# A change to a kernel

A Trainium2 kernel in raw Bass. Each change is traced through the code before it is run; then its result is given, and at the end why.

## The inputs

From the reference program:

~~~python
D_MODEL = 1024
BATCH = 1
SEQ = 512
DEPTH = 1
DEC_BATCH = 1
DEC_SEQ = 1024
PAST_LEN = 128
D_MIX = D_MODEL
A_WIDTH = D_MIX // 2
B_WIDTH = D_MIX - A_WIDTH
CHUNK = 128
A_HEADS = 4
A_HEAD_DIM = A_WIDTH // A_HEADS
POOL_WINDOWS = (2, 4, 8, 16)
B_GROUPS = len(POOL_WINDOWS)
B_GROUP_DIM = B_WIDTH // B_GROUPS
N_GROUPS = 4
EXPERTS_PER_GROUP = 8
N_EXPERTS = N_GROUPS * EXPERTS_PER_GROUP
TOP_K = 2
D_EXPERT = D_MODEL // 2
ROW_BLOCK = 128
N_MOD = 6
LN_EPS = 1e-5
ALPHA = (2.0 * DEPTH) ** 0.25
BETA = (8.0 * DEPTH) ** -0.25
kernel_name = "hybrid_sgu_pool_hmoe_encoder"
_drawn_inputs = setup_inputs
def setup_inputs(seed: int = 0) -> dict:
    key = jax.random.key(seed)
    ks = jax.random.split(key, 26)
    L = DEPTH
    def nrm(k, shape, s):
        return jax.random.normal(k, shape, jnp.float32) * s
    return {
        "x_prompt": nrm(ks[0], (BATCH, SEQ, D_MODEL), 1.0),
        "x_sample": nrm(ks[1], (DEC_BATCH, DEC_SEQ, D_MODEL), 1.0),
        "c_prompt": nrm(ks[2], (BATCH, D_MODEL), 1.0),
        "c_sample": nrm(ks[3], (DEC_BATCH, D_MODEL), 1.0),
        "w_ada": nrm(ks[4], (L, D_MODEL, N_MOD * D_MODEL), D_MODEL ** -0.5),
        "b_ada": nrm(ks[5], (L, N_MOD * D_MODEL), 0.02),
        "w_in": nrm(ks[6], (L, D_MODEL, 2 * A_WIDTH + B_WIDTH), D_MODEL ** -0.5),
        "v_norm_g": 1.0 + nrm(ks[7], (L, A_WIDTH), 0.02),
        "v_norm_b": nrm(ks[8], (L, A_WIDTH), 0.02),
        "w_spatial": nrm(ks[9], (L, A_HEADS, CHUNK, CHUNK), CHUNK ** -0.5),
        "b_spatial": 1.0 + nrm(ks[10], (L, A_HEADS, CHUNK), 0.1),
        "w_pool": nrm(ks[11], (L, B_GROUPS, B_GROUP_DIM, B_GROUP_DIM), B_GROUP_DIM ** -0.5),
        "pool_scale": 1.0 + nrm(ks[12], (L, B_WIDTH), 0.1),
        "w_out": nrm(ks[13], (L, D_MIX, D_MODEL), BETA * D_MIX ** -0.5),
        "ln1_g": 1.0 + nrm(ks[14], (L, D_MODEL), 0.02),
        "ln1_b": nrm(ks[15], (L, D_MODEL), 0.02),
        "w_route_group": nrm(ks[16], (L, D_MODEL, N_GROUPS), D_MODEL ** -0.5),
        "b_route_group": nrm(ks[17], (L, N_GROUPS), 0.01),
        "w_route_expert": nrm(ks[18], (L, D_MODEL, N_EXPERTS), D_MODEL ** -0.5),
        "b_route_expert": nrm(ks[19], (L, N_GROUPS, EXPERTS_PER_GROUP), 0.01),
        "w_gate_up": nrm(ks[20], (L, N_EXPERTS, D_MODEL, 2 * D_EXPERT), D_MODEL ** -0.5),
        "w_down": nrm(ks[21], (L, N_EXPERTS, D_EXPERT, D_MODEL), BETA * D_EXPERT ** -0.5),
        "ln2_g": 1.0 + nrm(ks[22], (L, D_MODEL), 0.02),
        "ln2_b": nrm(ks[23], (L, D_MODEL), 0.02),
    }
def setup_inputs(seed=0):
    import zlib
    import numpy as np
    out = dict(_drawn_inputs(seed))
    spreads = {}
    factors = {'v_norm_g': 5.944,
     'v_norm_b': 8.0,
     'b_route_group': 20.694,
     'b_route_expert': 13.566,
     'ln2_g': 7.961,
     'ln2_b': 8.214,
     'b_spatial': 3.036,
     'pool_scale': 2.76}
    for name, (base, spread) in spreads.items():
        noise = np.random.default_rng([zlib.crc32(name.encode()), seed]).standard_normal(out[name].shape)
        drawn = base * np.exp(spread * noise) if base else spread * noise
        out[name] = __import__('jax').numpy.asarray(drawn.astype(out[name].dtype))
    for name, factor in factors.items():
        out[name] = (out[name] * factor).astype(out[name].dtype)
    return out
~~~

## The kernel

This version passes the check below. Parts that the changes do not touch are left out, as marked.

~~~python
from contextlib import ExitStack
import concourse.bass as bass
from concourse import mybir
F32 = mybir.dt.float32
F32R = mybir.dt.float32r
I32 = mybir.dt.int32
ACT = mybir.ActivationFunctionType
ALU = mybir.AluOpType
AX = mybir.AxisListType
P = 128
D = 1024
KD = D // P
SEQS = (512, 1024)
T = sum(SEQS)
NT = T // P
SEQ_TILES = ((0, SEQS[0] // P), (SEQS[0] // P, NT))
AW = D // 2
HEADS = 4
# ... lines 19 to 21 left out
NE = NG * EPG
# ... lines 23 to 32 left out
F_SLOTS = 4
F_BANKS = 4
GU_SLOTS = 7
DN_SLOTS = 4
ADA_N = 256
CB = 2 * KD
NCOL = CB + HEADS + len(WINDOWS)
PT = 2 * P
NP = T // PT
FIRST_PAIRS, LAST_PAIRS = (0, 2), (1, 5)
# ... lines 43 to 55 stand in the diff
        self.eng, self.sem, self.carrier, self.base, self.n = eng, sem, carrier, 0, 0
    def done(self, ins):
        ins.then_inc(self.sem, 1)
        self.n += 1
    def sync(self):
        self.eng.wait_ge(self.sem, self.base + self.n)
# ... lines 62 to 71 left out
def encoder(nc, ins, outs):
    ctx = ExitStack()
    with ctx:
        names = []
        def sem(name):
            names.append(name)
            return ctx.enter_context(nc.semaphore(name))
        base = (nc.sbuf_base + 63) // 64 * 64
        top = nc.sbuf_usable_end
        class Region:
            def __init__(self, start):
                self.at = start
            def take(self, name, shape, dt=F32):
                n = 4
                for s in shape[1:]:
                    n *= s
                t = nc.alloc_sbuf_tensor_at(name, list(shape), dt, offset=self.at)
                self.at += (n + 31) // 32 * 32
                assert self.at <= top, (name, self.at - top)
                return t
        KB = 1024
        W0 = base
        Z0 = W0 + 96 * KB
        C0 = Z0 + 48 * KB
        r = Region(W0)
        win_h = r.take("win_h", [P, KD, 3 * AW], F32R)
        win_l = r.take("win_l", [P, KD, 3 * AW], F32R)
# ... lines 99 to 106 left out
        assert r.at <= C0
        gu_l = Region(W0).take("gu_l", [P, GU_SLOTS, 2, D], F32R)
# ... lines 109 to 121 stand in the diff
        ada_l = [Region(Z0 + (32 - 8 * s) * KB).take(f"ada_l{s}", [P, KD, ADA_N], F32R) for s in range(2)]
        ada_raw = [Region(Z0 + (32 - 8 * s) * KB).take(f"ada_raw{s}", [P, KD, ADA_N]) for s in range(2)]
        ada_h = Region(Z0 + 40 * KB).take("ada_h", [P, KD, ADA_N], F32R)
# ... lines 125 to 141 left out
        ident = r.take("ident", [P, P])
        half_neg = r.take("half_neg", [P, 1])
        c_cols = r.take("c_cols", [P, KD, 2])
        late_rows = [Region(TOP0 + KB * s).take(f"late_rows{s}", [4, ADA_N]) for s in range(2)]
        r = Region(C1)
        hT_h, hT_l, h_raw = [], [], []
# ... lines 148 to 151 left out
        XS0 = r.at
        xs = r.take("xs", [P, D])
        V0 = r.at
        v_sb = r.take("v_sb", [P, 2, AW])
        xs_b = Region(V0).take("xs_b", [P, D])
        gated_s = Region(V0).take("gated_s", [P, HEADS, PT])
# ... lines 158 to 168 stand in the diff
        c_hl = r.take("c_hl", [P, KD, 4], F32R)
        pair_sum = r.take("pair_sum", [4, 2])
        col_rows = r.take("col_rows", [NCOL, P])
        cols = r.take("cols", [P, NCOL])
        mod = r.take("mod", [P, 2, CB])
        gain1 = r.take("gain1", [P, 2, KD])
# ... lines 175 to 179 left out
        stat = r.take("stat", [P, 2, 6])
# ... lines 181 to 187 stand in the diff
        z2_h = [r.take(f"z2_h{s}", [P, KD, P], F32R) for s in range(2)]
# ... lines 189 to 199 left out
        tri = r.take("tri", [P, P])
        ones = r.take("ones", [P, P])
# ... lines 202 to 213 left out
        both = r.take("both", [P, NT, NE])
# ... lines 215 to 220 left out
        before = r.take("before", [P, NT + 1, NE])
# ... lines 222 to 265 left out
        ps = [ctx.enter_context(nc.psum_tensor(f"bank{b}", [P, 512], F32)) for b in range(8)]
# ... lines 267 to 272 left out
        def x_rows(q, t):
            return x_in[q][bass.ds((t - SEQ_TILES[q][0]) * P, P), :]
        def bcast(row, n):
            return row.to_broadcast([P, n])
        w_ada = ins["w_ada"][0].rearrange("(k p) n -> p k n", p=P)
        w_in = ins["w_in"][0].rearrange("(k p) n -> p k n", p=P)
# ... lines 279 to 281 left out
        S = {n: sem(n) for n in (
# ... lines 283 to 297 left out
            " y_idx y_scattered"
# ... lines 299 to 305 stand in the diff
        y_loaded = [sem(f"y_loaded{s}") for s in range(F_SLOTS)]
        x1_loaded = [sem(f"x1_loaded{g}") for g in range(NT // 4)]
        dn_loaded = [sem(f"dn_loaded{c}") for c in range(2)]
# ... lines 309 to 314 left out
        def z_cols(pair, s):
            if isinstance(pair, int):
# ... lines 317 to 323 stand in the diff
            return 0 if i in FIRST_PAIRS else -EDGE
        block = ctx.enter_context(nc.Block())
        @block.sync
# ... lines 327 to 395 stand in the diff
            load_x(11)
            for b, made in ((0, "u_made"), (1, "p_made")):
                sp.wait_ge(S[made], 2 * NP)
                for j in range(KD // 2):
                    if b == 1:
                        sp.wait_ge(wout_loaded[j], 16)
                    sp.dma_start(wout_raw[:, 2 * j:2 * j + 2, 2 * b, :], w_out[:, 2 * j:2 * j + 2, b * AW:(b + 1) * AW]).then_inc(wout_loaded[j], 16)
            sp.wait_ge(S["added_l"], 16 * N_LATE)
# ... lines 404 to 440 left out
            def load_gu(e, c):
# ... lines 442 to 445 left out
                src = w_gu[e, :, 2 * c:2 * c + 2, :] if isinstance(e, int) else w_gu[bass.ds(e, 1), :, 2 * c:2 * c + 2, :].rearrange("a p k n -> p (a k) n")
                sp.dma_start(gu_slot(gu_raw, e, c), src).then_inc(gu_loaded[c], 16)
            def load_dn(e, c):
# ... lines 449 to 452 left out
                src = w_dn[e, :, 2 * c:2 * c + 2, :] if isinstance(e, int) else w_dn[bass.ds(e, 1), :, 2 * c:2 * c + 2, :].rearrange("a p k n -> p (a k) n")
# ... lines 454 to 501 left out
        def _(pool):
# ... lines 503 to 505 left out
            nc.gpsimd.affine_select(out=ident[:], in_=ident[:], compare_op=ALU.not_equal, fill=1.0, base=0,
                                    pattern=[[-1, P]], channel_multiplier=1).then_inc(S["ident_made"], 1)
# ... lines 508 to 514 stand in the diff
                nc.gpsimd.tensor_tensor(v_rstd[:], v_mv[:, 1:2], half_neg[:], ALU.pow).then_inc(S["v_rs"], 1)
            def add_low(n):
                c = 2 * D + n * ADA_N
                pool.wait_ge(S["added_h"], 16 * (n + 1))
                nc.gpsimd.dma_start(mod_d[:, c:c + ADA_N], late_rows[n % 2][2:4, :], accum_op=ALU.add).then_inc(S["added_l"], 16)
            def add_rows(i, where):
                if (i, where) in POINTS:
                    n = POINTS.index((i, where))
                    c = 2 * D + n * ADA_N
                    if n >= 1:
                        add_low(n - 1)
# ... lines 526 to 543 stand in the diff
                pool.wait_ge(S["x1_ready"], t + 1)
# ... lines 545 to 627 left out
        def _(act):
            act.wait_ge(S["c_loaded"], 32)
            nc.scalar.activation(c_act[:], c_in[:], ACT.Silu).then_inc(S["c_silu"], 1)
            act.wait_ge(S["cT_made"], 1)
# ... lines 632 to 637 stand in the diff
                                     ps[b][:].rearrange("p (k m) -> p k m", k=4), ACT.Copy).then_inc(S["x0_ready"], 1)
            act.wait_ge(S["colsT_made"], 1)
            nc.scalar.activation(cols[:], ps[7][:, 0:NCOL], ACT.Copy).then_inc(S["cols_ready"], 1)
            def high_h(t):
# ... lines 642 to 685 stand in the diff
            def gelu_v(t):
# ... lines 687 to 690 left out
            def copy_p(i, b):
                act.wait_ge(S["p_made"], 2 * i + b + 1)
                act.wait_ge(S["p_kept"], i)
                nc.scalar.activation(pbuf[:, 2 * b:2 * b + 2, HALO:HALO + PT], ps[2 + b][:].rearrange("p (k m) -> p k m", k=2), ACT.Copy).then_inc(S["p_copied"], 1)
            def high_z(t, s, pair):
                if not (isinstance(t, int) and t < 2):
                    act.wait_ge(S["mix_made"], t - 1)
                nc.scalar.activation(z2_h[s][:], z_cols(pair, s), ACT.Copy).then_inc(S["z2_h_made"], 1)
            def high_wout(b):
# ... lines 700 to 729 stand in the diff
# ... lines 730 to 733 left out
                row_out(i, "p1")
                if i < NP - 1:
# ... lines 736 to 750 stand in the diff
# ... lines 751 to 815 left out
# ... lines 816 to 821 stand in the diff
# ... lines 822 to 862 left out
        def _(dve):
# ... lines 864 to 869 left out
            for g, w in enumerate(WINDOWS):
                st.done(nv.tensor_scalar(edge_w[:, 0, g, :], edge_i[:], float(w // 2), float(w), ALU.add, ALU.min))
                st.done(nv.tensor_scalar(edge_w[:, 1, g, :], edge_i[:], -1.0, float(EDGE + w // 2), ALU.mult, ALU.add))
            st.sync()
            for g, w in enumerate(WINDOWS):
# ... lines 875 to 882 stand in the diff
                st.sync()
            dve.wait_ge(S["ident_made"], 1)
            nv.tensor_tensor(pair_sum[:], ident[0:4, 0:2], ident[0:4, 2:4], ALU.add).then_inc(S["c_low"], 1)
            dve.wait_ge(S["c_ready"], 2)
            nv.tensor_tensor(c_hl[:, :, 2:4], ps[6][:, 0:2 * KD].rearrange("p (s k) -> p k s", s=2),
                             c_hl[:, :, 0:2].bitcast(F32), ALU.subtract).then_inc(S["c_low"], 1)
# ... lines 889 to 917 stand in the diff
                dve.wait_ge(S["xT_made"], t + 1)
                for k in range(KD):
                    last = nv.tensor_scalar(h_raw[t // 2 % 2][:, k, half], ps[6 + k // 4][:, (k % 4) * P:(k % 4 + 1) * P],
                                            gain1[:, q, k:k + 1], mod[:, q, k:k + 1], ALU.mult, ALU.add)
                last.then_inc(S["h_ready"], 1)
# ... lines 923 to 979 left out
            def b_out(i):
                dve.wait_ge(S["b_made"], i + 1)
                for b in range(2):
                    scale = cols[:, CB + HEADS + 2 * b:CB + HEADS + 2 * b + 2, None]
                    src = ps[6 + b][:].rearrange("p (g m) -> p g m", g=2)
# ... lines 985 to 988 left out
            def edge_out(i, bank, n):
                dve.wait_ge(S["fb_made"], n)
                nv.tensor_tensor(z2T[:, i, 4:8, PT - EDGE:PT], ps[bank][:, 0:4 * EDGE].rearrange("p (g m) -> p g m", g=4),
                                 cols[:, CB + HEADS:NCOL, None].to_broadcast([P, 4, EDGE]), ALU.mult).then_inc(S["fb_copied"], 1)
            def low_z(t, s, pair):
                dve.wait_ge(S["z2_h_made"], t + 1)
                nv.tensor_tensor(z2_l[s][:], z_cols(pair, s), z2_h[s][:].bitcast(F32), ALU.subtract).then_inc(S["z2_l_made"], 1)
            def low_wout(b):
                for j in range(KD // 2):
# ... lines 998 to 1016 stand in the diff
                if i - 1 in LAST_PAIRS:
                    edge_out(i - 1, 0, 1)
                low_late(i, "p1")
# ... lines 1020 to 1025 left out
                else:
                    low_z(0, 0, 0)
                    low_z(1, 1, 0)
# ... lines 1029 to 1035 stand in the diff
            b_out(NP - 1)
# ... lines 1037 to 1107 left out
            nv.tensor_tensor(both[:], oh[0][:], oh[1][:], ALU.add).then_inc(S["sel_ready"], 1)
# ... lines 1109 to 1138 left out
            end = cum[k]
# ... lines 1140 to 1144 left out
            for c in range(2):
                step(nv.tensor_tensor(e_t[:], pos[:], oh[c][:], ALU.mult))
                step(nv.tensor_reduce(slot_f[:, c, :], e_t[:], AX.X, ALU.add))
            step(nv.tensor_copy(slot_i[:], slot_f[:]))
            st.done(nv.tensor_scalar(blk_i[:], slot_i[:], 7, None, ALU.logical_shift_right))
# ... lines 1150 to 1156 stand in the diff
                step(nv.tensor_tensor(pick_in[:, c], iota_r[:, None, :].to_broadcast([P, NT, P]),
# ... lines 1158 to 1215 left out
            def f_residual(t):
                q, bank = 0 if t < SEQ_TILES[0][1] else 1, 2 * (t % F_BANKS)
# ... lines 1218 to 1250 left out
        def _(pe):
            mm = nc.tensor.matmul
# ... lines 1253 to 1256 left out
            def transposes(t, banks, x):
                for k in range(KD):
                    last = nc.tensor.transpose(ps[banks + k // 4][:, (k % 4) * P:(k % 4 + 1) * P], x[:, k * P:(k + 1) * P], ident[:])
                last.then_inc(S["xT_made"], 1)
            def chunk(bank, j, part, k, s, start, stop):
                out, c = ps[bank + j // 2][:, j % 2 * PT:(j % 2 + 1) * PT], slice(part * AW + j * P, part * AW + (j + 1) * P)
                mm(out, win_h[:, k, c], hT_h[s][:, k, :], start=start, stop=False)
                mm(out, win_h[:, k, c], hT_l[s][:, k, :], start=False, stop=False)
                return mm(out, win_l[:, k, c], hT_h[s][:, k, :], start=False, stop=stop)
            def v_part(half, k, s, start, stop):
# ... lines 1267 to 1292 stand in the diff
                    last.then_inc(S["late_made"], 1)
# ... lines 1294 to 1331 left out
            nc.tensor.transpose(ps[6][:, 0:2 * KD], c_act[:], ident[0:2 * KD, 0:2 * KD]).then_inc(S["cT_made"], 1)
            pe.wait_ge(S["x_loaded"], 32)
            transposes(0, 0, xs)
            transposes(1, 2, xs_b)
            pe.wait_ge(S["rows_loaded"], 48)
# ... lines 1337 to 1353 stand in the diff
                for j in range(4):
# ... lines 1355 to 1360 stand in the diff
                        last.then_inc(S["v_made"], 1)
                for j in range(4):
# ... lines 1363 to 1371 stand in the diff
                pe.wait_ge(S["hT_l_made"], 2 * i)
                for b in range(2):
# ... lines 1374 to 1376 left out
                    for j in (2 * b, 2 * b + 1):
# ... lines 1378 to 1381 left out
# ... lines 1382 to 1388 stand in the diff
# ... lines 1389 to 1392 left out
                pe.wait_ge(S["late_row"], late_by(i, "u3"))
                for b in range(2):
# ... lines 1395 to 1400 left out
                    if i < NP - 1:
# ... lines 1402 to 1405 left out
                        else:
                            pe.wait_ge(S["h_ready"], t - 2)
                        transposes(t, 6, xs)
                for half in range(2):
                    pe.wait_ge(S["late_row"], late_by(i, ("p1", "p3")[half]))
# ... lines 1411 to 1418 stand in the diff
                    pe.wait_ge(S["h2T_copied"], t)
# ... lines 1420 to 1457 left out
                    route(2 * i + s - 2)
# ... lines 1459 to 1474 stand in the diff
                    last = mm(ps[7][:, 0:3 * TAB], pick_in[:, c, t, :], pick_v[:, c, t].rearrange("p v b -> p (v b)"),
# ... lines 1476 to 1484 left out
            def gate_up(i, e):
# ... lines 1486 to 1488 left out
                for c in range(4):
                    pe.wait_ge(S["gu_split_l"], 4 * e + c + 1)
                    w_h, w_l = gu_slot(gu_h, e, c), gu_slot(gu_l, e, c)
                    for b in range(2):
                        n = slice(512 * b, 512 * (b + 1))
                        for k in range(2):
                            kk = 2 * c + k
# ... lines 1496 to 1504 left out
            def down(i, e):
                pe.wait_ge(S["aT_l_made"], i + 1)
                pe.wait_ge(S["y_ready"], i + 1)
                for c in range(2):
                    pe.wait_ge(S["dn_split_l"], 2 * e + c + 1)
                    w_h, w_l = dn_slot(dn_h, e, c), dn_slot(dn_l, e, c)
                    for b in range(2):
                        n = slice(512 * b, 512 * (b + 1))
                        for k in range(2):
                            kk = 2 * c + k
# ... lines 1515 to 1547 left out
def kernel(**inputs):
# ... lines 1549 to 1553 left out
    for name in INPUTS:
        a = np.ascontiguousarray(inputs[name])
        arrays[f"in_{name}"] = a
        ins[name] = nc.dram_tensor(f"in_{name}", a.shape, mybir.dt.from_np(a.dtype), kind="ExternalInput").ap()
# ... lines 1558 to 1561 left out
~~~

## The check

Each version is built for the chip and then run in the instruction-level simulator with its race detector on. The run must end, and the outputs must be finite and agree with the reference within bounds. A version can fail by a data race, a semaphore race, a deadlock, NaN or inf, wrong values, a read of memory that it has not written, or a refusal by the build. The simulator fills memory that was never written with NaN and refuses most reads of bytes that still belong to an earlier tile. The race detector takes semaphore waits and drains, with what follows from them, as order. Queue order serves between TensorE's matmuls and transposes, except in the row-tile case below; on another engine it does not order a compute instruction's write after an earlier compute instruction's read, whatever the distance. It also counts as data races, when nothing orders them, two engines on one PSUM bank and 32-partition quadrant, reads included; two matmuls from different row tiles of one tiling mode into one bank and quadrant; and two Pool instructions in which different Q7 cores both read or both write the same 16 partitions, the cores being counted from each operand's start partition. A wait on an engine's compute instruction covers its earlier compute instructions. Most reads of SBUF or PSUM bytes last written under another tensor's name are refused, padding included.

## Change 1, to the kernel above

~~~diff
--- before.py
+++ after.py
@@ -43,13 +43,15 @@
 EDGE = 8
 HALO = 16
 PW = HALO + PT + EDGE
-ADA0_SLOTS = 2
-WIN_SLOTS = 4
-POINTS = ((1, "u3"), (1, "p1"), (1, "p3"), (1, "vb"),
-          (2, "u1"), (2, "u3"), (2, "p1"), (2, "p3"), (2, "vb"),
-          (3, "u1"), (3, "p1"), (3, "vb"))
-POINT_BANK = {"u1": 2, "u3": 3, "p1": 4, "p3": 5, "vb": 3}
-POINT_ORDER = ("u1", "u3", "p1", "p3", "vb")
+ADA0_SLOTS = 3
+WIN_SLOTS = 3
+N_OPEN = 2
+POINTS = ((0, "k6"), (0, "k7"),
+          (1, "u1"), (1, "u3"), (1, "p1"), (1, "p3"),
+          (2, "u1"), (2, "u3"), (2, "p1"), (2, "p3"),
+          (3, "u1"), (3, "p1"))
+POINT_BANK = {"k6": 6, "k7": 7, "u1": 2, "u3": 3, "p1": 4, "p3": 5}
+POINT_ORDER = ("k6", "k7", "u1", "u3", "p1", "p3")
 N_LATE = len(POINTS)
 class Steps:
     def __init__(self, eng, sem, carrier):
@@ -109,13 +111,15 @@
         dn_l = Region(W0 + 2 * GU_SLOTS * 2 * D * 4).take("dn_l", [P, DN_SLOTS, 2, D], F32R)
         r = Region(Z0)
         ada0_raw, ada0_h, ada0_l = [], [], []
-        for _ in range(ADA0_SLOTS):
-            ada0_l.append(Region(r.at).take(f"ada0_l{_}", [P, KD, ADA_N], F32R))
-            ada0_raw.append(r.take(f"ada0_raw{_}", [P, KD, ADA_N]))
-            ada0_h.append(r.take(f"ada0_h{_}", [P, KD, ADA_N], F32R))
+        for at in (Z0, Z0 + 16 * KB, C0 + 1312 + 40 * KB):
+            ada0_l.append(Region(at).take(f"ada0_l{len(ada0_l)}", [P, KD, ADA_N], F32R))
+            ada0_raw.append(Region(at).take(f"ada0_raw{len(ada0_raw)}", [P, KD, ADA_N]))
+        for at in (Z0 + 8 * KB, Z0 + 24 * KB):
+            ada0_h.append(Region(at).take(f"ada0_h{len(ada0_h)}", [P, KD, ADA_N], F32R))
+        r = Region(Z0 + 32 * KB)
         win_raw = [r.take(f"win_raw{s}", [P, 3 * AW]) for s in range(2)]
         r = Region(C0 + 1312 + 4 * KD * PT * 2)
-        win_raw += [r.take(f"win_raw{s}", [P, 3 * AW]) for s in (2, 3)]
+        win_raw += [r.take(f"win_raw{s}", [P, 3 * AW]) for s in (2,)]
         sp_l = Region(Z0 + 16 * KB).take("sp_l", [2, AW])
         sp_r = Region(Z0 + 18 * KB).take("sp_r", [2, AW])
         r = Region(Z0 + 24 * KB)
@@ -158,11 +162,12 @@
         PB0 = r.at
         pbuf = r.take("pbuf", [P, len(WINDOWS), PW])
         AB0 = r.at
+        assert PB0 == C0 + 1312 + 40 * KB
         abuf = r.take("abuf", [P, len(WINDOWS), PW])
-        mod_hl = [Region(AB0 + KB * s).take(f"mod_hl{s}", [4, ADA_N]) for s in range(2)]
         SP0 = r.at
         w_spT = r.take("w_spT", [P, HEADS, P])
         s_off = r.take("s_off", [P, HEADS, P])
+        mod_hl = [Region(r.at - 2 * KB + KB * s).take(f"mod_hl{s}", [4, ADA_N]) for s in range(2)]
         w_pool = r.take("w_pool", [P, len(WINDOWS), P])
         c_in = r.take("c_in", [2 * KD, P])
         c_act = r.take("c_act", [2 * KD, P])
@@ -181,7 +186,7 @@
         mv = r.take("mv", [P, 2])
         rstd = r.take("rstd", [P, 1])
         nmr = r.take("nmr", [P, 1])
-        g2_rows = Region(XS0).take("g2_rows", [2, D])
+        g2_rows = Region(Z0 + 8 * KB).take("g2_rows", [2, D])
         assert C1 == C0 + 1312
         assert r.at <= TOP0
         r = Region(C1)
@@ -299,7 +304,7 @@
             " last_loaded y_summed f_gated f_taken f_centre f_squared f_var f_rstd_made f_gained f_ready f_stored"
             " dve_steps pool_steps dve_carrier pool_carrier sp_carrier"
         ).split()}
-        ada_loaded = [sem(f"ada_loaded{s}") for s in range(2)]
+        ada_loaded = [sem(f"ada_loaded{s}") for s in range(ADA0_SLOTS)]
         win_loaded = [sem(f"win_loaded{s}") for s in range(WIN_SLOTS)]
         wout_loaded = [sem(f"wout_loaded{j}") for j in range(KD // 2)]
         gu_loaded = [sem(f"gu_loaded{c}") for c in range(4)]
@@ -317,7 +322,7 @@
                 return z2T[:, pair, :, s * P:(s + 1) * P]
             return z2T[:, bass.ds(pair, 1), :, s * P:(s + 1) * P].rearrange("p a k m -> p (a k) m")
         def late_slot(n):
-            return (n + 1) % 2 if n < 9 else 0
+            return n % 2 if n < N_LATE - 1 else 0
         def late_by(i, where):
             return sum((j, POINT_ORDER.index(w)) <= (i, POINT_ORDER.index(where)) for j, w in POINTS)
         def pooled_from(i):
@@ -327,69 +332,77 @@
         def _(sp):
             sp.dma_start(c_in[0:KD, :], ins["c_prompt"].rearrange("a (k p) -> (a k) p", p=P)).then_inc(S["c_loaded"], 16)
             sp.dma_start(c_in[KD:2 * KD, :], ins["c_sample"].rearrange("a (k p) -> (a k) p", p=P)).then_inc(S["c_loaded"], 16)
+            def load_ada0(k):
+                slot = k % ADA0_SLOTS
+                if k >= ADA0_SLOTS:
+                    sp.wait_ge(S["ada_made"], k - ADA0_SLOTS + 1)
+                for m in range(2):
+                    if k < KD:
+                        c, n = m * D + k * P, P
+                    else:
+                        c, n = 2 * D + (k - KD) * ADA_N + m * P, P
+                    sp.dma_start(ada0_raw[slot][:, :, m * P:(m + 1) * P], w_ada[:, :, c:c + n]).then_inc(ada_loaded[slot], 16)
+            def load_win(k):
+                if k >= WIN_SLOTS:
+                    sp.wait_ge(S["win_l_made"], k - WIN_SLOTS + 1)
+                sp.dma_start(win_raw[k % WIN_SLOTS][:], w_in[:, k, :]).then_inc(win_loaded[k % WIN_SLOTS], 16)
+            load_ada0(0)
             sp.dma_start(xs[:], x_rows(0, 0)).then_inc(S["x_loaded"], 16)
             sp.dma_start(xs_b[:], x_rows(0, 1)).then_inc(S["x_loaded"], 16)
             sp.dma_start(col_rows[0:CB, :], ins["b_ada"].rearrange("a (c p) -> (a c) p", p=P)[0:CB, :]).then_inc(S["rows_loaded"], 16)
             sp.dma_start(col_rows[CB:CB + HEADS, :], ins["v_norm_g"].rearrange("a (c p) -> (a c) p", p=P)).then_inc(S["rows_loaded"], 16)
             sp.dma_start(col_rows[CB + HEADS:NCOL, :], ins["pool_scale"].rearrange("a (c p) -> (a c) p", p=P)).then_inc(S["rows_loaded"], 16)
+            load_win(0)
+            load_ada0(1)
+            load_win(1)
             def load_x(t):
-                sp.wait_ge(S["xT_made"], t)
+                if t >= 4:
+                    sp.wait_ge(S["xT_made"], t)
                 sp.dma_start(xs[:], x_rows(0 if t < SEQ_TILES[0][1] else 1, t)).then_inc(S["x_loaded"], 16)
-            def load_ada0(k):
-                slot = k % ADA0_SLOTS
-                if k >= ADA0_SLOTS:
-                    sp.wait_ge(S["ada_made"], k - ADA0_SLOTS + 1)
-                for m in range(2):
-                    c = m * D + k * P
-                    sp.dma_start(ada0_raw[slot][:, :, m * P:(m + 1) * P], w_ada[:, :, c:c + P]).then_inc(ada_loaded[slot], 16)
             def load_ada(n):
-                slot = late_slot(n)
-                if n >= 2:
-                    sp.wait_ge(S["late_made"], n - 1 if n < 10 else n)
+                if n >= 4:
+                    sp.wait_ge(S["late_made"], n - N_OPEN - (1 if n < N_LATE - 1 else 0))
                 c = 2 * D + n * ADA_N
-                sp.dma_start(ada_raw[slot][:], w_ada[:, :, c:c + ADA_N]).then_inc(ada_loaded[slot], 16)
-            load_ada0(0)
-            load_ada0(1)
-            for k in range(KD):
-                if k >= WIN_SLOTS:
-                    sp.wait_ge(S["win_l_made"], k - WIN_SLOTS + 1)
-                sp.dma_start(win_raw[k % WIN_SLOTS][:], w_in[:, k, :]).then_inc(win_loaded[k % WIN_SLOTS], 16)
-                if k + 2 < KD:
-                    load_ada0(k + 2)
-                if k == 1:
+                sp.dma_start(ada_raw[late_slot(n)][:], w_ada[:, :, c:c + ADA_N]).then_inc(ada_loaded[late_slot(n)], 16)
+            sp.wait_ge(S["xT_made"], 1)
+            sp.dma_start(xs[:], x_rows(0, 2)).then_inc(S["x_loaded"], 16)
+            sp.wait_ge(S["xT_made"], 2)
+            sp.dma_start(xs_b[:], x_rows(0, 3)).then_inc(S["x_loaded"], 16)
+            load_win(2)
+            for k in range(2, KD + N_OPEN):
+                load_ada0(k)
+                if 3 <= k + 1 < KD:
+                    load_win(k + 1)
+                if k == 3:
                     sp.dma_start(w_spT[:], ins["w_spatial"][0].rearrange("h q p -> q h p")).then_inc(S["wsp_loaded"], 16)
-                if k == 2:
+                if k == 4:
                     for q in range(2):
                         sp.dma_start(mod_d[q:q + 1, 2 * D:], ins["b_ada"][:, 2 * D:]).then_inc(S["mod_init"], 16)
-                if k == 5:
-                    load_x(2)
+            sp.wait_ge(S["win_l_made"], KD)
+            load_ada(2)
+            load_x(4)
+            sp.wait_ge(S["ada_made"], KD + N_OPEN)
+            load_ada(3)
             sp.wait_ge(S["spl_ones"], 1)
             sp.dma_start(sp_l[0:1, :], ins["v_norm_b"]).then_inc(S["sp_rows_loaded"], 16)
             sp.dma_start(sp_r[1:2, :], ins["b_spatial"].rearrange("a h q -> a (h q)")).then_inc(S["sp_rows_loaded"], 16)
-            load_ada(0)
             sp.dma_start(w_pool[:], ins["w_pool"][0].rearrange("g c d -> c g d")).then_inc(S["small_loaded"], 16)
             for dst, src in ((router_w[:, :, 0:NG], ins["w_route_group"][0].rearrange("(k p) n -> p k n", p=P)),
                              (router_w[:, :, NG:NG + NE], ins["w_route_expert"][0].rearrange("(k p) n -> p k n", p=P)),
                              (router_b[:, 0:NG], bcast(ins["b_route_group"], NG)),
                              (router_b[:, NG:NG + NE], bcast(ins["b_route_expert"].rearrange("a g e -> a (g e)"), NE))):
                 sp.dma_start(dst, src).then_inc(S["small_loaded"], 16)
-            load_x(3)
-            sp.wait_ge(S["win_l_made"], KD)
-            load_ada(1)
-            load_ada(2)
-            load_x(4)
-            load_ada(3)
+            load_ada(4)
+            load_ada(5)
             load_x(5)
-            load_ada(4)
+            load_ada(6)
             load_x(6)
-            load_ada(5)
-            load_ada(6)
             load_ada(7)
+            load_ada(8)
             load_x(7)
-            load_ada(8)
-            load_x(8)
             load_ada(9)
             load_ada(10)
+            load_x(8)
             load_x(9)
             load_ada(11)
             load_x(10)
@@ -508,7 +521,7 @@
             st.done(pool.memset(half_neg[:], -0.5))
             nc.gpsimd.iota(edge_i[:], pattern=[[1, EDGE]], base=0, channel_multiplier=0,
                            allow_small_or_imprecise_dtypes=True).then_inc(S["edge_iota"], 1)
-            pool.wait_ge(S["ada_made"], KD)
+            pool.wait_ge(S["ada_made"], KD + N_OPEN)
             pool.memset(sp_l[:], 1.0).then_inc(S["spl_ones"], 1)
             def power(t):
                 pool.wait_ge(S["v_stats"], t + 1)
@@ -526,18 +539,17 @@
                     pool.wait_ge(S["late_row"], n + 1)
                     nc.gpsimd.dma_start(mod_d[:, c:c + ADA_N], late_rows[n % 2][0:2, :], accum_op=ALU.add).then_inc(S["added_h"], 16)
             pool.wait_ge(S["mod_init"], 32)
+            add_rows(0, "k6")
+            add_rows(0, "k7")
             power(0)
             power(1)
             for i in range(1, NP):
-                if i >= 2:
-                    power(2 * i - 1)
                 for where in ("u1", "u3", "p1", "p3"):
                     add_rows(i, where)
+                    if (i, where) == POINTS[-1]:
+                        add_low(N_LATE - 1)
                 power(2 * i)
-                add_rows(i, "vb")
-                if (i, "vb") == POINTS[-1]:
-                    add_low(N_LATE - 1)
-            power(NT - 1)
+                power(2 * i + 1)
             def second(t):
                 pool.wait_ge(S["var_ready"], t + 1)
                 nc.gpsimd.tensor_tensor(rstd[:], mv[:, 1:2], half_neg[:], ALU.pow).then_inc(S["rstd_ready"], 1)
@@ -632,6 +644,13 @@
             c_ps = ps[6][:, 0:2 * KD].rearrange("p (s k) -> p k s", s=2)
             nc.scalar.activation(c_hl[:, :, 0:2], c_ps, ACT.Copy).then_inc(S["c_ready"], 1)
             nc.scalar.activation(c_cols[:], c_ps, ACT.Copy).then_inc(S["c_ready"], 1)
+            def high_ada0(k):
+                slot = k % ADA0_SLOTS
+                act.wait_ge(ada_loaded[slot], 32 * (k // ADA0_SLOTS + 1))
+                if k >= 2:
+                    act.wait_ge(S["ada_made"], k - 1)
+                nc.scalar.activation(ada0_h[k % 2][:], ada0_raw[slot][:], ACT.Copy).then_inc(S["ada_h_made"], 1)
+            high_ada0(0)
             act.wait_ge(S["xT_made"], 2)
             for b in range(4):
                 nc.scalar.activation(h_raw[0][:, 4 * (b % 2):4 * (b % 2) + 4, b // 2 * P:(b // 2 + 1) * P],
@@ -642,44 +661,52 @@
                 half = slice(t % 2 * P, (t % 2 + 1) * P)
                 act.wait_ge(S["h_ready"], t - 1)
                 nc.scalar.activation(hT_h[t // 2 % 2][:, :, half], h_raw[t // 2 % 2][:, :, half], ACT.Copy).then_inc(S["hT_h_made"], 1)
-            def high_ada0(k):
-                slot = k % ADA0_SLOTS
-                act.wait_ge(ada_loaded[slot], 32 * (k // ADA0_SLOTS + 1))
-                if k >= ADA0_SLOTS:
-                    act.wait_ge(S["ada_made"], k - ADA0_SLOTS + 1)
-                nc.scalar.activation(ada0_h[slot][:], ada0_raw[slot][:], ACT.Copy).then_inc(S["ada_h_made"], 1)
             def mod_hl_out(k):
                 act.wait_ge(S["ada_made"], k + 1)
                 if k >= 2:
                     act.wait_ge(S["mod_cols"], k - 1)
                 nc.scalar.activation(mod_hl[k % 2][:], ps[6 + k % 2][0:4, 0:ADA_N], ACT.Copy).then_inc(S["mod_hl_made"], 1)
-            high_ada0(0)
-            high_ada0(1)
-            mod_hl_out(0)
-            for k in range(KD):
+            def high_win(k):
                 act.wait_ge(win_loaded[k % WIN_SLOTS], 16 * (k // WIN_SLOTS + 1))
                 nc.scalar.activation(win_h[:, k, :], win_raw[k % WIN_SLOTS][:], ACT.Copy).then_inc(S["win_h_made"], 1)
+            def k_high(k):
                 act.wait_ge(S["k_mod"], k + 1)
                 nc.scalar.activation(hT_h[0][:, k, :], h_raw[0][:, k, :], ACT.Copy).then_inc(S["k_high"], 1)
+            def open_row(n):
+                act.wait_ge(S["ada_made"], KD + n + 1)
+                nc.scalar.activation(late_rows[n][:], ps[6 + n][0:4, 0:ADA_N], ACT.Copy).then_inc(S["late_row"], 1)
+            mod_hl_out(0)
+            high_win(0)
+            k_high(0)
+            high_ada0(1)
+            high_win(1)
+            mod_hl_out(1)
+            high_ada0(2)
+            high_win(2)
+            for k in range(1, KD):
+                k_high(k)
                 if k + 1 < KD:
                     mod_hl_out(k + 1)
+                else:
+                    open_row(0)
+                if k + 2 < KD + N_OPEN:
+                    high_ada0(k + 2)
                 if k + 2 < KD:
-                    high_ada0(k + 2)
+                    high_win(k + 2)
             def high_late(n):
-                slot = late_slot(n)
-                act.wait_ge(ada_loaded[slot], 32 * (KD // ADA0_SLOTS) + 16 * sum(late_slot(m) == slot for m in range(n + 1)))
-                if n >= 1:
-                    act.wait_ge(S["late_made"], n)
-                nc.scalar.activation(ada_h[:], ada_raw[slot][:], ACT.Copy).then_inc(S["late_h_made"], 1)
+                act.wait_ge(ada_loaded[late_slot(n)], (128, 96)[late_slot(n)] + 16 * sum(late_slot(m) == late_slot(n) for m in range(N_OPEN, n + 1)))
+                if n > N_OPEN:
+                    act.wait_ge(S["late_made"], n - N_OPEN)
+                nc.scalar.activation(ada_h[:], ada_raw[late_slot(n)][:], ACT.Copy).then_inc(S["late_h_made"], 1)
+            def high_for(i, where):
+                if (i, where) in POINTS:
+                    high_late(POINTS.index((i, where)))
             def row_out(i, where):
                 if (i, where) in POINTS:
                     n = POINTS.index((i, where))
-                    act.wait_ge(S["late_made"], n + 1)
-                    if n >= 2:
-                        act.wait_ge(S["added_l"], 16 * (n - 1))
+                    act.wait_ge(S["late_made"], n - N_OPEN + 1)
+                    act.wait_ge(S["added_l"], 16 * (n - 1))
                     nc.scalar.activation(late_rows[n % 2][:], ps[POINT_BANK[where]][0:4, 0:ADA_N], ACT.Copy).then_inc(S["late_row"], 1)
-                    if n + 1 < N_LATE:
-                        high_late(n + 1)
             def gelu_u(i, b):
                 act.wait_ge(S["u_made"], 2 * i + b + 1)
                 nc.scalar.activation(z2T[:, i, 2 * b:2 * b + 2, :], ps[b][:].rearrange("p (k m) -> p k m", k=2), ACT.Gelu_apprx_tanh).then_inc(S["u_gelu"], 1)
@@ -700,30 +727,30 @@
                 for j in range(KD // 2):
                     act.wait_ge(wout_loaded[j], 16 * (b + 1))
                     nc.scalar.activation(wout_h[:, 2 * j:2 * j + 2, 2 * b, :], wout_raw[:, 2 * j:2 * j + 2, 2 * b, :], ACT.Copy).then_inc(S["wout_h_made"], 1)
+            open_row(1)
             high_h(2)
+            high_h(3)
             gelu_u(0, 0)
             gelu_u(0, 1)
-            high_h(3)
+            high_for(1, "u1")
             gelu_v(0)
             gelu_v(1)
             copy_p(0, 0)
             copy_p(0, 1)
-            high_late(0)
             act.wait_ge(S["wspT_made"], 1)
             nc.scalar.activation(w_spT[:], ps[4][:].rearrange("p (h q) -> p h q", h=HEADS), ACT.Copy).then_inc(S["wspT_ready"], 1)
             act.wait_ge(S["rowsum_made"], 1)
             nc.scalar.activation(sp_r[0:1, :], ps[5][0:1, :], ACT.Copy, scale=-2.0).then_inc(S["rowsum_ready"], 1)
-            gelu_u(1, 0)
-            act.wait_ge(S["off_made"], 1)
-            nc.scalar.activation(s_off[:], ps[4][:].rearrange("p (h q) -> p h q", h=HEADS), ACT.Copy).then_inc(S["off_ready"], 1)
-            gelu_u(1, 1)
-            row_out(1, "u3")
             for i in range(1, NP):
-                if i >= 2:
-                    gelu_u(i, 0)
-                    row_out(i, "u1")
-                    gelu_u(i, 1)
-                    row_out(i, "u3")
+                gelu_u(i, 0)
+                row_out(i, "u1")
+                high_for(i, "u3")
+                if i == 1:
+                    act.wait_ge(S["off_made"], 1)
+                    nc.scalar.activation(s_off[:], ps[4][:].rearrange("p (h q) -> p h q", h=HEADS), ACT.Copy).then_inc(S["off_ready"], 1)
+                gelu_u(i, 1)
+                row_out(i, "u3")
+                high_for(i, "p1")
                 if i == NP - 1:
                     act.wait_ge(S["v_made"], NT - 2)
                     act.wait_ge(S["b_copied"], 2)
@@ -736,15 +763,16 @@
                     high_h(2 * i + 2)
                 else:
                     high_wout(0)
+                high_for(i, "p3")
                 copy_p(i, 1)
                 row_out(i, "p3")
                 if i < NP - 1:
                     high_h(2 * i + 3)
+                    high_for(i + 1, "u1")
                 gelu_v(2 * i)
                 if i == NP - 1:
                     high_wout(1)
                 gelu_v(2 * i + 1)
-                row_out(i, "vb")
             def normalise(t):
                 act.wait_ge(S["shift_ready"], t + 1)
                 nc.scalar.activation(res[:], res[:], ACT.Identity, scale=rstd[:, 0:1], bias=nmr[:, 0:1]).then_inc(S["res_normed"], 1)
@@ -816,6 +844,7 @@
             act.wait_ge(S["tab_ready"], 1)
             for c in range(2):
                 high_dn(0, c)
+            act.wait_ge(S["g2_added"], 16)
             n_blocks = act.value_load(block_n[0:1, 0:1], min_val=NE, max_val=MAXBLK)
             last_block = act.value_load(block_n[0:1, 1:2], min_val=NE - 1, max_val=MAXBLK - 1)
             def expert_of(i):
@@ -875,8 +904,6 @@
                 st.done(nv.tensor_scalar(edge_w[:, 1, g, :], edge_w[:, 1, g, :], float(w), None, ALU.min))
             st.sync()
             st.done(nv.reciprocal(edge_w[:], edge_w[:]))
-            st.done(nv.memset(pbuf[:, :, 0:HALO], 0.0))
-            st.done(nv.memset(pbuf[:, :, HALO + PT:PW], 0.0))
             st.sync()
             def high_gain(lo):
                 st.done(nv.tensor_scalar(gain1[:, :, lo:lo + 1], mod[:, :, KD + lo:KD + lo + 1], 1.0, None, ALU.add))
@@ -889,29 +916,55 @@
             def low_ada0(k):
                 slot = k % ADA0_SLOTS
                 dve.wait_ge(S["ada_h_made"], k + 1)
-                nv.tensor_tensor(ada0_l[slot][:], ada0_raw[slot][:], ada0_h[slot][:].bitcast(F32), ALU.subtract).then_inc(S["ada_l_made"], 1)
-            low_ada0(0)
-            low_ada0(1)
-            dve.wait_ge(S["cols_ready"], 1)
-            dve.wait_ge(S["x0_ready"], 4)
-            for k in range(KD):
+                nv.tensor_tensor(ada0_l[slot][:], ada0_raw[slot][:], ada0_h[k % 2][:].bitcast(F32), ALU.subtract).then_inc(S["ada_l_made"], 1)
+            def low_win(k):
+                dve.wait_ge(S["win_h_made"], k + 1)
+                nv.tensor_tensor(win_l[:, k, :], win_raw[k % WIN_SLOTS][:], win_h[:, k, :].bitcast(F32), ALU.subtract).then_inc(S["win_l_made"], 1)
+            def modulate_k(pair, k, src):
+                return nv.tensor_scalar(h_raw[pair][:, k, :], src, gain1[:, 0, k:k + 1], mod[:, 0, k:k + 1], ALU.mult, ALU.add)
+            def mods(k):
                 dve.wait_ge(S["mod_cols"], k + 1)
-                nv.tensor_tensor(mod[:, :, k:2 * KD:KD], ps[6 + k % 2][:, ADA_N:ADA_N + 4].rearrange("p (c s) -> p s c", s=2),
+                nv.tensor_tensor(mod[:, :, k:2 * KD:KD], ps[6 + k % 2][:, 0:4].rearrange("p (c s) -> p s c", s=2),
                                  cols[:, None, k:2 * KD:KD].to_broadcast([P, 2, 2]), ALU.add).then_inc(S["mod_made"], 1)
                 dve.wait_ge(S["mod_made"], k + 1)
                 high_gain(k)
-                nv.tensor_scalar(h_raw[0][:, k, :], h_raw[0][:, k, :], gain1[:, 0, k:k + 1], mod[:, 0, k:k + 1], ALU.mult, ALU.add).then_inc(S["k_mod"], 1)
-                dve.wait_ge(S["win_h_made"], k + 1)
-                nv.tensor_tensor(win_l[:, k, :], win_raw[k % WIN_SLOTS][:], win_h[:, k, :].bitcast(F32), ALU.subtract).then_inc(S["win_l_made"], 1)
+                modulate_k(0, k, h_raw[0][:, k, :]).then_inc(S["k_mod"], 1)
+            def k_low(k):
                 dve.wait_ge(S["k_high"], k + 1)
                 nv.tensor_tensor(hT_l[0][:, k, :], h_raw[0][:, k, :], hT_h[0][:, k, :].bitcast(F32), ALU.subtract).then_inc(S["k_low"], 1)
-                if k + 2 < KD:
+            def next_pair(k, bank):
+                return modulate_k(1, k, ps[bank][:, PT:2 * PT])
+            low_ada0(0)
+            dve.wait_ge(S["cols_ready"], 1)
+            dve.wait_ge(S["x0_ready"], 4)
+            mods(0)
+            low_win(0)
+            k_low(0)
+            low_ada0(1)
+            low_win(1)
+            low_ada0(2)
+            for k in range(1, KD):
+                mods(k)
+                if k >= 2:
+                    next_pair(k - 2, 6 + k % 2)
+                if k + 1 < KD:
+                    low_win(k + 1)
+                k_low(k)
+                if k < KD - 1:
                     low_ada0(k + 2)
+            dve.wait_ge(S["xT_made"], 3)
+            next_pair(KD - 2, 6)
+            dve.wait_ge(S["xT_made"], 4)
+            next_pair(KD - 1, 7).then_inc(S["h_ready"], 2)
+            low_ada0(KD + 1)
+            for part in (slice(0, HALO), slice(HALO + PT, PW)):
+                st.done(nv.memset(pbuf[:, :, part], 0.0))
+            st.sync()
             def low_late(i, where):
                 if (i, where) in POINTS:
                     n = POINTS.index((i, where))
                     slot = late_slot(n)
-                    dve.wait_ge(S["late_h_made"], n + 1)
+                    dve.wait_ge(S["late_h_made"], n - N_OPEN + 1)
                     nv.tensor_tensor(ada_l[slot][:], ada_raw[slot][:], ada_h[:].bitcast(F32), ALU.subtract).then_inc(S["late_l_made"], 1)
             def modulate(t):
                 q, half = 0 if t < SEQ_TILES[0][1] else 1, slice(t % 2 * P, (t % 2 + 1) * P)
@@ -998,19 +1051,17 @@
                     dve.wait_ge(S["wout_h_made"], KD // 2 * b + j + 1)
                     nv.tensor_tensor(wout_l[:, 2 * j:2 * j + 2, 2 * b, :], wout_raw[:, 2 * j:2 * j + 2, 2 * b, :],
                                      wout_h[:, 2 * j:2 * j + 2, 2 * b, :].bitcast(F32), ALU.subtract).then_inc(S["wout_l_made"], 1)
-            dve.wait_ge(S["win_l_made"], KD)
-            modulate(2)
             low_h(2)
-            modulate(3)
             low_h(3)
+            low_late(1, "u1")
             norm_v(0)
             norm_v(1)
             pool_p(0)
             low_late(1, "u3")
             for i in range(1, NP):
                 if i >= 2:
+                    low_late(i, "u1")
                     norm_v(2 * i - 1)
-                    low_late(i, "u1")
                     low_late(i, "u3")
                 gate_u(i - 1)
                 b_out(i - 1)
@@ -1029,7 +1080,6 @@
                     low_wout(0)
                 pool_p(i)
                 norm_v(2 * i)
-                low_late(i, "vb")
             low_wout(1)
             norm_v(NT - 1)
             gate_u(NP - 1)
@@ -1150,7 +1200,6 @@
             step(nv.tensor_scalar(in_i[:], slot_i[:], P - 1, None, ALU.bitwise_and))
             st.done(nv.tensor_copy(blk_f[:], blk_i[:]))
             step(nv.tensor_copy(in_f[:], in_i[:]))
-            dve.wait_ge(S["g2_added"], 16)
             for c in range(2):
                 st.done(nv.tensor_tensor(pick_blk[:, c], iota_r[:, None, 0:TAB].to_broadcast([P, NT, TAB]),
                                          blk_f[:, c, :, None].to_broadcast([P, NT, TAB]), ALU.is_equal))
@@ -1267,26 +1316,34 @@
                 c, m = slice(AW, 2 * AW), slice(half * P, (half + 1) * P)
                 return three(ps[4 + half][:], hT_h[s][:, k, m], hT_l[s][:, k, m], win_h[:, k, c], win_l[:, k, c], start, stop)
             def ada0_mm(k):
-                slot = k % ADA0_SLOTS
                 if k == 1:
                     pe.wait_ge(S["cols_ready"], 1)
                 if k >= 2:
-                    pe.wait_ge(S["mod_made"], k - 1)
+                    pe.wait_ge(S["k_low"], k - 1)
+                if k == KD + 1:
+                    pe.wait_ge(S["h_ready"], 2)
                 pe.wait_ge(S["ada_l_made"], k + 1)
                 for kk in range(KD):
-                    mm(ps[6 + k % 2][0:4, 0:ADA_N], c_hl[:, kk, :], ada0_h[slot][:, kk, :], start=kk == 0, stop=False)
-                    last = mm(ps[6 + k % 2][0:4, 0:ADA_N], c_hl[:, kk, :], ada0_l[slot][:, kk, :], start=False, stop=kk == KD - 1)
+                    mm(ps[6 + k % 2][0:4, 0:ADA_N], c_hl[:, kk, :], ada0_h[k % 2][:, kk, :], start=kk == 0, stop=False)
+                    last = mm(ps[6 + k % 2][0:4, 0:ADA_N], c_hl[:, kk, :], ada0_l[k % ADA0_SLOTS][:, kk, :], start=False, stop=kk == KD - 1)
                 last.then_inc(S["ada_made"], 1)
             def mod_columns(k):
                 pe.wait_ge(S["mod_hl_made"], k + 1)
                 for c in range(2):
-                    last = mm(ps[6 + k % 2][:, ADA_N + 2 * c:ADA_N + 2 * c + 2], mod_hl[k % 2][:, c * P:(c + 1) * P], pair_sum[:], start=True, stop=True)
+                    last = mm(ps[6 + k % 2][:, 2 * c:2 * c + 2], mod_hl[k % 2][:, c * P:(c + 1) * P], pair_sum[:], start=True, stop=True)
                 last.then_inc(S["mod_cols"], 1)
+            def next_pair(k, bank):
+                if k == 0:
+                    pe.wait_ge(S["x_loaded"], 64)
+                for a, x in enumerate((xs, xs_b)):
+                    last = nc.tensor.transpose(ps[bank][:, PT + a * P:PT + (a + 1) * P], x[:, k * P:(k + 1) * P], ident[:])
+                if k >= KD - 2:
+                    last.then_inc(S["xT_made"], 1)
             def late_mm(i, where):
                 if (i, where) in POINTS:
                     n = POINTS.index((i, where))
                     slot, out = late_slot(n), ps[POINT_BANK[where]][0:4, 0:ADA_N]
-                    pe.wait_ge(S["late_l_made"], n + 1)
+                    pe.wait_ge(S["late_l_made"], n - N_OPEN + 1)
                     for kk in range(KD):
                         mm(out, c_hl[:, kk, :], ada_h[:, kk, :], start=kk == 0, stop=False)
                         last = mm(out, c_hl[:, kk, :], ada_l[slot][:, kk, :], start=False, stop=kk == KD - 1)
@@ -1337,17 +1394,8 @@
             nc.tensor.transpose(ps[7][:, 0:NCOL], col_rows[:], ident[0:NCOL, 0:NCOL]).then_inc(S["colsT_made"], 1)
             pe.wait_ge(S["c_low"], 2)
             ada0_mm(0)
-            ada0_mm(1)
             mod_columns(0)
             for k in range(KD):
-                if k + 2 < KD:
-                    ada0_mm(k + 2)
-                if k + 1 < KD:
-                    mod_columns(k + 1)
-                if k == KD - 1:
-                    pe.wait_ge(S["x_loaded"], 48)
-                    pe.wait_ge(S["mod_made"], KD)
-                    transposes(2, 6, xs)
                 pe.wait_ge(S["k_low"], k + 1)
                 pe.wait_ge(S["win_l_made"], k + 1)
                 first, end = k == 0, k == KD - 1
@@ -1355,6 +1403,14 @@
                     last = chunk(0, j, 0, k, 0, first and j % 2 == 0, end and j % 2 == 1)
                     if end and j % 2:
                         last.then_inc(S["u_made"], 1)
+                if 1 <= k < KD - 1:
+                    pe.wait_ge(S["mod_hl_made"], k + 2)
+                    next_pair(k - 1, 6 + (k + 1) % 2)
+                    mod_columns(k + 1)
+                elif end:
+                    pe.wait_ge(S["late_row"], 1)
+                    next_pair(KD - 2, 6)
+                    next_pair(KD - 1, 7)
                 for half in range(2):
                     last = v_part(half, k, 0, first, end)
                     if end:
@@ -1363,9 +1419,10 @@
                     last = chunk(2, j, 2, k, 0, first and j % 2 == 0, end and j % 2 == 1)
                     if end and j % 2:
                         last.then_inc(S["p_made"], 1)
-            pe.wait_ge(S["x_loaded"], 64)
-            pe.wait_ge(S["h_ready"], 1)
-            transposes(3, 6, xs)
+                if k == 0:
+                    ada0_mm(1)
+                    mod_columns(1)
+                ada0_mm(k + 2)
             pe.wait_ge(S["small_loaded"], 80)
             for i in range(1, NP):
                 s = i % 2
@@ -1382,7 +1439,6 @@
                         if i == 1:
                             spatial_weights(j)
                     pe.wait_ge(S["p_copied"], 2 * i)
-                    pe.wait_ge(S["late_row"], late_by(i - 1, "vb"))
                     late_mm(i, ("u1", "u3")[b])
                 spatial(i - 1)
                 pe.wait_ge(S["h_ready"], 2 * i)
@@ -1411,8 +1467,6 @@
                     for k in range(KD):
                         last = v_part(half, k, s, k == 0, k == KD - 1)
                     last.then_inc(S["v_made"], 1)
-                pe.wait_ge(S["p_copied"], 2 * i + 2)
-                late_mm(i, "vb")
             def h2_transposes(t):
                 pe.wait_ge(S["h2_ready"], t + 1)
                 if not (isinstance(t, int) and t == 0):
@@ -1459,16 +1513,16 @@
             for t in (NT - 2, NT - 1):
                 h2_transposes(t)
                 route(t)
+            pe.wait_ge(S["sel_ready"], 1)
+            sel = both[:].rearrange("p t e -> p (t e)")
+            mm(ps[0][:, 0:NT * NE], tri[:], sel, start=True, stop=True)
+            mm(ps[1][:, 0:NT * NE], ones[:], sel, start=True, stop=True).then_inc(S["ranks_made"], 1)
             pe.wait_ge(S["g2_loaded"], 32)
             pe.wait_ge(S["res_ready"], NT)
             for b in range(2):
                 for k in range(KD):
                     last = mm(ps[2 + b][0:2, :], c_cols[:, k, :], g2_raw[b][:, k, :], start=k == 0, stop=k == KD - 1)
             last.then_inc(S["g2_made"], 1)
-            pe.wait_ge(S["sel_ready"], 1)
-            sel = both[:].rearrange("p t e -> p (t e)")
-            mm(ps[0][:, 0:NT * NE], tri[:], sel, start=True, stop=True)
-            mm(ps[1][:, 0:NT * NE], ones[:], sel, start=True, stop=True).then_inc(S["ranks_made"], 1)
             for c in range(2):
                 pe.wait_ge(S["pick_ready"], c + 1)
                 for t in range(NT):
~~~

### Trace

1. The hunks, in order.
   - Constants: ada0 slots become 3, win slots 3; two "open" points (banks 6, 7); no "vb" point.
   - Buffers: ada0_l/ada0_raw at Z0, Z0+16K and PB0; two ada0_h; one win_raw dropped; mod_hl moved to the last 2 KB ending at s_off; g2_rows to Z0+8K.
   - Semaphores: ada_loaded has 3 entries; late_slot changed.
   - SP: loads reordered. load_ada(2) follows `win_l_made`, load_ada(3) follows `ada_made`.
   - Pool: `spl_ones` later; open rows added; powers regrouped.
   - ACT: high_ada0, high_win, k_high, open_row, high_for reordered; g2_added wait added.
   - DVE: mods, next_pair, low_win reordered; pbuf halo memsets later; g2_added wait removed.
   - PE: next_pair transposes in the k loop; ada0_mm(8), (9) added; g2 matmul after ranks.

2. Banks 6 and 7 in the k loop. PE at trip k writes `next_pair(k - 1, 6 + (k + 1) % 2)`, then `mod_columns(k + 1)`. At k=1 that is bank 6, columns 256:512, after `mod_hl_made` reaches 3, so ACT has read ada0_mm(2)'s rows. DVE at k=2 waits `mod_cols` 3, then reads columns 0:4 and 256:512 of bank 6. Does PE overwrite bank 6 too soon? ada0_mm(4) waits `k_low` 3, and k_low(2) follows next_pair(0) on DVE. At k=6 bank 7 takes pair column 5, read by DVE at k=7 before k_low(7), which PE's trip 7 awaits. Trip 7's `late_row` 1 covers open_row(0)'s read of bank 6. ada0_mm(9) waits `h_ready` 2, after DVE's last bank 7 read. Closed.

3. mod_columns now writes columns 0:4 with start=True. The rows beneath have already been copied by ACT, and clearing the bits does not erase data; nothing later accumulates on the transposes. The values stand.

4. Does the start deadlock? PE needs ada_l_made 1, then mod_hl_made 1 from ACT's mod_hl_out(0). DVE mods(0) gives k_mod 1, ACT k_high(0) gives k_high 1, DVE k_low(0), PE trip 0. ada0_mm(1) needs high_ada0(1) and low_ada0(1), neither dependent on later PE work. At a middle trip, k=4, PE needs k_low 5 and win_l_made 5 and then mod_hl_made 6. ACT's mod_hl_out(5) needs ada0_mm(5), issued at trip 3. At the end, ACT's high_ada0(9) needs ada_made 8, from trip 5. There is no cycle in these lines.

5. Slot 2 lies on pbuf (4480 bytes) and the first 3712 bytes of abuf. Could the halo memset hit ada0_l[2] while ada0_mm(8) reads it? mm(8) is issued at the end of trip 6. DVE has waited `xT_made` 4, from trip 7 on PE, and that wait covers earlier PE instructions. ACT's copy_p waits p_made, also trip 7. Closed.

6. mod_hl shares bytes with s_off. s_off is written after `off_made`, in pair 1, while mod_columns(7) ran at trip 6. No overlap in time.

7. ada0_h alternates: high_ada0(k) waits ada_made k-1, so mm(k-2) is done. Raw slots: load_ada0(k) waits ada_made k-2, so mm(k-3) is done. gelu_u(0,0) may land on slot 0 if z2T is at Z0 (its line is left out); open_row(1) comes earlier on ACT and waits ada_made 10, so mm(9) is finished either way.

8. x loads: the third waits xT_made 1 and the fourth xT_made 2. Both follow x_loaded 32, so PE's wait on 64 has only its own four loads. load_x(4) waits xT_made 4. Sound.

9. The ada_loaded counts. Slot 0 takes k=0, 3, 6, 9, 32 each, total 128; slot 1 takes 1, 4, 7, total 96. high_late's bases `(128, 96)` match. Are the increments separate at each wait? load_ada0(3) waits ada_made 1, which follows ACT's wait for 32. load_ada0(6) waits ada_made 4, which follows the wait for 64. load_ada0(9) waits ada_made 7, which follows the wait for 96. So ada0 loads are guarded against one another.

10. Next on the same semaphore comes late load n=2: `late_slot(2)` is 0, so `sp.dma_start(ada_raw[late_slot(n)][:]...)` adds 16 to ada_loaded[0]. Its function waits only `if n >= 4`; SP's preceding line is `sp.wait_ge(S["win_l_made"], KD)`. Does win_l_made 8 imply that high_ada0(9) has passed its wait? DVE's low_win(7) is at k=6 (`low_win(k + 1)`) and needs ACT's high_win(7), at ACT trip 5. high_ada0(9) is at ACT trip 7, after k_high(7) and open_row(0). Nothing makes low_win(7) follow it.

11. So SP may issue load_ada0(9)'s two DMAs and then load_ada(2) while ACT has yet to pass `act.wait_ge(ada_loaded[slot], 32 * (k // ADA0_SLOTS + 1))`, here 128. From 96, one half of ada0(9) plus load_ada(2) gives 96+16+16 = 128. Can SP's queue order save it? The Trainium skill's DMA page says completion is not FIFO per issuing engine, and that two DMAs in flight sharing one semaphore let a later one fill an earlier wait's count. The wait can thus be met by different increments, with half of ada0_raw[0] still landing.

12. Is another guard present? The `ada_made` KD + N_OPEN wait stands after load_ada(2), before load_ada(3); it protects slot 1 only. load_x(4) with its xT_made wait is after it too. In the old file load_ada(0) came after `spl_ones`, itself behind ada_made KD, so all ada0 waits had passed; the new placement of load_ada(2) loses that.

13. Later late loads: load_ada(4) waits late_made 1, so mm for n=2 is done, and with it ACT's wait for 144. load_ada(11), slot 0 after n=10 in slot 0, waits late_made 9, which is n=10. Both separate.

14. Pool: open_row(0) and (1) fill fresh late_rows; row_out n=2 waits added_l 16. PE's bank 7 reuse in pair 1 follows hT_l_made 2, whose chain passes through ACT after open_row(1). `then_inc(..., 2)` on h_ready is unusual, since the skill's quick reference has compute semaphores step by 1; no printed line shows a refusal. The reader of g2_made and the users behind g2_added are left out.

15. Weighing: the only open fault on the printed lines is ada_loaded[0], where load_ada(2)'s 16 is unordered with ACT's wait for 128. That lack of order holds on every schedule, so a detector that follows waits should report it. The stale read it permits would also be a data race, but it arises through the ambiguous wait. Forecast: a semaphore race.

Verdict before the run: it fails with a semaphore race (chance of passing: 19 in 100).

### Result

The version failed with a semaphore race.

~~~text
SemaphoreRace: Activation (I-1306) waits for semaphore $231 ada_loaded0 >= 128, which can be met by SP (I-278) (incremented it to 112), SP (I-279) (incremented it to 128) and also by SP (I-279) (incremented it to 128), SP (I-281) (incremented it to 144): on hardware the wait may pass after either.
~~~

## Trying a fix

Steps 10 to 12 found this. In the message, SP I-278 and I-279 are load_ada0(9)'s two halves, taking ada_loaded0 to 112 and 128; I-281 is load_ada(2), taking it to 144. Activation I-1306 is high_ada0(9). SP needs a wait on that copy, `ada_h_made` 10, before load_ada(2).

~~~diff
--- before.py
+++ after.py
@@ -380,4 +380,5 @@
                         sp.dma_start(mod_d[q:q + 1, 2 * D:], ins["b_ada"][:, 2 * D:]).then_inc(S["mod_init"], 16)
             sp.wait_ge(S["win_l_made"], KD)
+            sp.wait_ge(S["ada_h_made"], KD + N_OPEN)
             load_ada(2)
             load_x(4)
~~~

`ada_h_made` reaches 10 only when high_ada0(9) completes, which is after its wait for 128; load_ada(2)'s increment then follows that wait. No deadlock comes of it: high_ada0(9) needs `ada_made` 8 and loads that SP has already issued. The `win_l_made` wait stays, since ada_raw0 shares bytes with win_raw. Slot 1 is guarded by `ada_made` 10. The risk left is a second fault in reused buffers or in left-out lines, hidden by the early stop. Chance of passing: 77 in 100.

The patched version deadlocked.

~~~text
DeadlockException: Deadlock detected!
simulate(): machine quiescent with 49 timeline(s) still parked — deadlock:
  core 0 I-1433: parked on SemWait { wait: SyncWait { sync_type: semaphore, id: 231, ant_name: Some("ada_loaded0"), wait_mode: sem_ge_imm, wait_value: Some(224), wait_reg: None }, receive_overhead_ns: 4 }
  core 0 I-2523: parked on SemWait { wait: SyncWait { sync_type: semaphore, id: 138, ant_name: Some("late_h_made"), wait_mode: sem_ge_imm, wait_value: Some(10), wait_reg: None }, receive_overhead_ns: 7 }
  core 0 I-2525: parked on DeviceAcquire { device: Engine { engine: DVE, component: WAIT_STAGE }, role: OTHER, parts: DeviceParts { mask: 65535, mode: 0 } }
  core 0 I-2526: parked on DeviceAcquire { device: Engine { engine: DVE, component: WAIT_STAGE }, role: OTHER, parts: DeviceParts { mask: 65535, mode: 0 } }
[cut]
~~~

### A second try, on top of the first

The race is gone; a deadlock that it hid shows. I-1433 waits for ada_loaded0 >= 224 = 128 + 6*16, with late loads 2, 4, 6, 8, 10 and 11 in slot 0, so it is high_late(11). I-2523 waits for `late_h_made` 10, low_late(3, "p1"). The message is cut and names no SP or PE wait. The change made POINTS[11] (3, "p1"), formerly (3, "vb"), yet left load_ada(11) behind load_x(9), which waits `xT_made` 9, tile 8's transposes in pair 3. Likely PE runs late_mm(3, "p1") before them, in the left-out lines, and that needs load_ada(11): a cycle. The old order had (3, "p1")'s load before load_x(9). Swapping the two lines restores this; loads 5, 8 and 9 already precede the tile that needs them.

~~~diff
--- before.py
+++ after.py
@@ -405,6 +405,6 @@
             load_ada(10)
             load_x(8)
+            load_ada(11)
             load_x(9)
-            load_ada(11)
             load_x(10)
             load_x(11)
~~~

load_ada(11) then waits only `late_made` 9, from late_mm(3, "u1"), which needs loads already issued; load_x(8) still comes first for tile 8. Slot 0's previous reader is that same matmul, and high_late(10) has passed its count, so the buffer and the semaphore stay guarded. The cycle rests on left-out PE lines. Beyond pair 3 the new order of g2 work, of the z region and of the final rows is untested, and another fault may wait there. Chance of passing: 76 in 100.

The patched version passed the check.

The runs confirm both orders on this check; the patched version was not run on a chip. The two edits cure the faults, and all of the change's new buffers and points stay. `load_ada(2)` gives up its overlap with `high_ada0(9)`'s wait and copy. The place of `late_mm(3, "p1")` before `transposes(8)` was guessed from left-out lines; the pass fits it.

## Why change 1 failed

For a wait for at least a count of DMA increments, an increment that it did not count is safe only when ordered after the wait or after the increments that it counted; the first late load was neither. Before the change it stood behind `spl_ones`, which Pool raised after `ada_made` KD.

The deadlock's rule: a load must not stand in SP's queue behind a wait that can be met only after the load's own consumer has run.

A chip could be harmed by the race too: ACT could copy half-landed `ada0_raw[0]`.

The trace in hindsight. The forecast was right. Steps 10 and 11 decided it and hold, and their count matches the message's threshold. Step 15's "only open fault" passed over the place of `load_ada(11)`, behind `load_x(9)` and its wait for `xT_made` 9. Step 4 looked for a deadlock only in the k loop, and step 13 checked the semaphore of `load_ada(11)` but not the waits ahead of it in SP's queue. The second run showed the deadlock that lay behind the race; the first message gave no sign of it. Step 14 leaves the g2 readers open, since their lines are left out. Its doubt over `then_inc(..., 2)` on `h_ready` is settled for the build and simulator, since the patched version keeps that line. Step 13's later loads drew no complaint there either, on the same semaphores, with `load_ada(11)` moved before `load_x(9)`.

To carry over. When a change moves a DMA load and it increments a semaphore that earlier loads share, check that the wait before its issue implies that the last consumer of those loads whose wait does not count the moved load has already passed its own wait, or that all the increments which that wait counts have arrived. When a change moves a load's consumer earlier or the load later, check too that no wait ahead of the load in its queue depends on that consumer.
